# A change to a kernel

A Trainium2 kernel in raw Bass. Each change is traced through the code before it is run; then its result is given, and at the end why.

## The inputs

From the reference program:

~~~python
D_MODEL = 1024
BATCH = 1
SEQ = 1024
DEPTH = 1
DA_HEADS = 4
DA_HEAD_DIM = 64
DA_V_DIM = 2 * DA_HEAD_DIM
GLA_HEADS = 4
GLA_DK = 64
GLA_DV = 128
GLA_GATE_RANK = 16
GLA_TAU = 16.0
GLA_CHUNK = 64
MEM_LEN = 256
XA_HEADS = 4
XA_HEAD_DIM = 128
N_BRANCH = 3
PEER_HEADS = 8
PEER_N_KEYS = 128
PEER_N_EXPERTS = PEER_N_KEYS * PEER_N_KEYS
PEER_QDIM = 256
PEER_TOPK = 16
PEER_TOKEN_BLOCK = 128
Q_BLOCK = 128
RMS_EPS = 1e-6
D_IN_PROJ = (3 * DA_HEADS * 2 * DA_HEAD_DIM + 2 * GLA_HEADS * GLA_DK + 2 * GLA_HEADS * GLA_DV + GLA_GATE_RANK + XA_HEADS * XA_HEAD_DIM + N_BRANCH * D_MODEL)
kernel_name = "hybrid_diffattn_gla_memxattn_peer"
_drawn_inputs = setup_inputs
def setup_inputs(seed: int = 0) -> dict:
    key = jax.random.key(seed)
    ks = iter(jax.random.split(key, 32))
    L, D = DEPTH, D_MODEL
    f32 = jnp.float32
    def nrm(shape, scale):
        return jax.random.normal(next(ks), shape, f32) * scale
    def gain(shape):
        return 1.0 + 0.02 * jax.random.normal(next(ks), shape, f32)
    da_w = DA_HEADS * DA_V_DIM
    gla_w = GLA_HEADS * GLA_DV
    xa_w = XA_HEADS * XA_HEAD_DIM
    return {
        'x': nrm((BATCH, SEQ, D), 1.0),
        'mem': nrm((BATCH, MEM_LEN, D), 1.0),
        'mix_norm_w': gain((L, D)),
        'w_in': nrm((L, D, D_IN_PROJ), D ** -0.5),
        'da_q_norm_w': gain((L, DA_HEAD_DIM)),
        'da_k_norm_w': gain((L, DA_HEAD_DIM)),
        'da_lambda': nrm((L, 4, DA_HEAD_DIM), 0.1),
        'da_out_norm_w': gain((L, DA_V_DIM)),
        'gla_w_gate': nrm((L, GLA_GATE_RANK, GLA_HEADS * GLA_DK), GLA_GATE_RANK ** -0.5),
        'gla_b_gate': nrm((L, GLA_HEADS * GLA_DK), 0.01),
        'gla_out_norm_w': gain((L, GLA_DV)),
        'mem_norm_w': gain((L, D)),
        'w_mem_kv': nrm((L, D, 2 * xa_w), D ** -0.5),
        'xa_q_norm_w': gain((L, XA_HEAD_DIM)),
        'xa_k_norm_w': gain((L, XA_HEAD_DIM)),
        'w_br_da': nrm((L, da_w, D), da_w ** -0.5),
        'w_br_gla': nrm((L, gla_w, D), gla_w ** -0.5),
        'w_br_xa': nrm((L, xa_w, D), xa_w ** -0.5),
        'w_out': nrm((L, D, D), D ** -0.5),
        'ffn_norm_w': gain((L, D)),
        'peer_w_q': nrm((L, D, PEER_HEADS * PEER_QDIM), D ** -0.5),
        'peer_sub_keys': nrm((L, 2, PEER_N_KEYS, PEER_QDIM // 2), (PEER_QDIM // 2) ** -0.5),
        'peer_u': nrm((L, PEER_N_EXPERTS, D), D ** -0.5),
        'peer_v': nrm((L, PEER_N_EXPERTS, D), 0.1),
    }
def setup_inputs(seed=0):
    import zlib
    import numpy as np
    out = dict(_drawn_inputs(seed))
    spreads = {}
    factors = {'mix_norm_w': 3.014,
     'da_q_norm_w': 7.815,
     'da_k_norm_w': 6.785,
     'da_out_norm_w': 49.592,
     'gla_b_gate': 21.89,
     'gla_out_norm_w': 20.088,
     'mem_norm_w': 8.0,
     'xa_q_norm_w': 8.0,
     'xa_k_norm_w': 8.0,
     'ffn_norm_w': 58.279}
    for name, (base, spread) in spreads.items():
        noise = np.random.default_rng([zlib.crc32(name.encode()), seed]).standard_normal(out[name].shape)
        drawn = base * np.exp(spread * noise) if base else spread * noise
        out[name] = jnp.asarray(drawn.astype(out[name].dtype))
    for name, factor in factors.items():
        out[name] = (out[name] * factor).astype(out[name].dtype)
    return out
~~~

## The kernel

This version passes the check below. Parts that the changes do not touch are left out, as marked.

~~~python
from contextlib import ExitStack
import numpy as np
import concourse.bass as bass
from concourse import mybir
F32 = mybir.dt.float32
U32 = mybir.dt.uint32
ALU = mybir.AluOpType
ACT = mybir.ActivationFunctionType
AX = mybir.AxisListType.X
P = 128
HP = 64
D = 1024
SEQ = 1024
KC = D // P
NT = 2
T = NT * P
TILES = (2, 2, 2, 2)
STEPS = len(TILES)
EPS = 1e-6
DA_H, DA_D, DA_V = 4, 64, 128
GL_H, GL_K, GL_V, GL_R, GL_TAU = 4, 64, 128, 16, 16.0
CH = 64
SUB = 16
CLAMP = 60.0 * GL_TAU
XA_H, XA_D = 4, 128
HEADS, NKEY, TOPK = 8, 128, 16
LAM_INIT = 0.8 - 0.6 * 1.0
SLOPE = [2.0 ** (-8.0 * (h + 1) / DA_H) for h in range(DA_H)]
MASKED = -1.0e30
LOWEST = -3.0e38
WHOLE, SHORT = 4, 4
CAND = WHOLE * TOPK + (TOPK - WHOLE) * SHORT
C_DAQ, C_DAK, C_DAV = 0, 512, 1024
C_GQK, C_GV, C_GR, C_GG = 1536, 2048, 2560, 3072
C_XQ, C_GATE = 3088, 3600
HALF = 512
K_ID, K_TRI, K_RESET, K_IOTA, K_DIST, K_QS, K_ID2, K_END = 0, 128, 192, 448, 464, 1488, 1496, 1560
def constant_table():
    c = np.zeros((P, K_END), np.float32)
    p = np.arange(P)[:, None]
    c[:, K_ID:K_TRI] = np.eye(P)
    c[:, K_TRI:K_RESET] = (p % CH) <= np.arange(CH)[None]
    c[:, K_RESET:K_IOTA] = (np.arange(T) % CH != 0)[None]
    c[:, K_IOTA:K_DIST] = np.arange(TOPK)[None]
    dist = np.arange(SEQ)[None] - (SEQ - P) - p
    c[:, K_DIST:K_QS] = np.where(dist <= 0, dist, MASKED)
    c[:, K_QS:K_ID2] = [DA_D ** -0.5 / SLOPE[m // 2] for m in range(2 * DA_H)]
    c[:, K_ID2:K_END] = (p % HP) == np.arange(HP)[None]
    return c
def tiles(n):
    return TILES[n - 1] if n else NT
def ntok(n):
    return tiles(n) * P
def tile0(n):
    return sum(TILES[:n - 1])
def x_loads(n, t):
    return 1 + 2 * sum(tiles(m) > t for m in range(1, n)) + 1 if n else 1
def units(n):
    return [(t, h) for t in range(tiles(n)) for h in range(DA_H)]
def units_before(n):
    return DA_H * tile0(n)
RANKS = 6
def front(n):
    ts = range(tiles(n))
    return [("K", n), ("V", n)], [("KT", n, t) for t in ts], [("Q", n)], [("GQK", n)] + [("QT", n, t) for t in ts]
def places_of(n):
    if n == 0:
        return [("XT", 0, 0), ("XT", 0, 1), ("MK", 0), ("MV", 0), ("MKT", 0)] + [("XT", 1, t) for t in range(tiles(1))] + sum(front(1), [])
    ts = range(tiles(n))
    out = [("GG", n), ("GL", n), ("XQ", n), ("XQT", n)] + [("XS", n, t) for t in ts]
    for t in ts:
        out += [("XPT", n, t), ("XO", n, t)]
    last = len(units(n)) - 1
    for u in range(len(units(n))):
        out += [("S", n, u, 0), ("S", n, u, 1)]
        if u:
            out += [("WT", n, u - 1), ("OV", n, u - 1)]
    out += [("WT", n, last), ("OV", n, last)]
    out += [("GV", n), ("KD", n)] + [("AT", n, t) for t in ts]
    for c in range(ntok(n) // CH):
        out += [("GO", n, c), ("SU", n, c)]
    out += [("GR", n), ("OT", n, 0), ("OT", n, 1)]
    for hf in range(2):
        for b in range(3):
            out += [("GATE", n, hf, b), ("BR", n, hf, b)]
    out += [("WO", n, 0), ("WO", n, 1)] + [("X2T", n, t) for t in ts]
    out += [("WQ", n, 0), ("WQ", n, 1), ("SC", n, 0), ("WQ", n, 2), ("SC", n, 1)]
    if n < STEPS:
        out += [("XT", n + 1, t) for t in range(tiles(n + 1))]
    out += [("WQ", n, 3), ("SC", n, 2), ("SC", n, 3)]
    ranks = [[("R", n, t, i) for i in range(RANKS)] for t in ts]
    if n < STEPS:
        kv, kt, q, rest = front(n + 1)
        out += kv + ranks[0][:2] + kt + ranks[0][2:] + q
        return out + (ranks[1][:2] + rest + ranks[1][2:] if tiles(n) > 1 else rest)
    return out + sum(ranks, [])
NBANK = 3
JOBS = [job for n in range(STEPS + 1) for job in places_of(n) if job[0] != "R"]
PLACE = {job: (i % NBANK, i // NBANK) for i, job in enumerate(JOBS)}
W_BLOCKS = []
W_PARTS = {"rows": 4, "cols": 4, "two": 2}
W_WIDTH = 1024
def need(kind, at, job, how):
    W_BLOCKS.extend((kind, at, job, (how, i)) for i in range(W_PARTS[how]))
for _nb in range(2):
    need("mkv", _nb * HALF, (("MK", 0), ("MV", 0))[_nb], "rows")
for _n in range(1, STEPS + 1):
    if _n == 1:
        for _job, _at in (("K", C_DAK), ("V", C_DAV), ("Q", C_DAQ), ("GQK", C_GQK)):
            need("in", _at, (_job, 1), "cols" if _job == "GQK" else "rows")
    for _job, _at in (("XQ", C_XQ), ("GV", C_GV), ("GR", C_GR)):
        need("in", _at, (_job, _n), "rows")
# ... lines 113 to 120 left out
    if _n < STEPS:
        for _job, _at in (("K", C_DAK), ("V", C_DAV), ("Q", C_DAQ), ("GQK", C_GQK)):
            need("in", _at, (_job, _n + 1), "cols" if _job == "GQK" else "rows")
W_SLOTS = 5
W_AT = {(job, part): i for i, (_, _, job, (_, part)) in enumerate(W_BLOCKS)}
W_EARLY = [(job, part) for _, _, job, (how, part) in W_BLOCKS if part + 1 < W_PARTS[how]]
W_STORED = {}
for _kind, _at, _, _part in W_BLOCKS:
    W_STORED.setdefault((_kind, _at, _part), len(W_STORED))
def weight_blocks(arrays):
    out = np.empty((len(W_STORED), P, W_WIDTH), np.float32)
    for (kind, at, (how, i)), b in W_STORED.items():
        w = arrays[kind].reshape(-1, P, arrays[kind].shape[1]).transpose(1, 0, 2)[:, :, at:at + HALF]
        parts = W_PARTS[how]
        if how == "rows":
            w = w[:, i * KC // parts:(i + 1) * KC // parts, :]
        else:
            w = w[:, :, i * HALF // parts:(i + 1) * HALF // parts]
        out[b] = w.reshape(P, W_WIDTH)
    return out
NORMS = [("MK", 0)] + [(what, n) for n in range(1, STEPS + 1) for what in ("K", "Q", "XQ", "DA", "GLA")]
NB = HEADS * TOPK
PAIRS = NB // 2
DIAGS, QS = 3, 4
ROWS = 8
KV_ROWS, KV_UNTIL = 4, 0.72
EXTRA = W_SLOTS // 2 + KV_ROWS
GATHERS = SEQ // P * NB
STEP_OF_TILE = [n for n in range(1, STEPS + 1) for _ in range(tiles(n))]
def step_of(g):
    return STEP_OF_TILE[g // NB]
def pair0(n):
    return PAIRS * tile0(n)
def kv_step(i):
    return STEP_OF_TILE[2 * i]
def row_buffers(g):
    n = step_of(g)
    if n == STEPS:
        return [*range(ROWS, ROWS + EXTRA), *range(ROWS)]
    share = (g - 2 * pair0(n)) / (tiles(n) * NB)
    kv = [ROWS + i for i in range(KV_ROWS) if kv_step(i) > n + 2 or kv_step(i) == n + 2 and share < KV_UNTIL]
    return list(range(ROWS)) + kv
def ring():
    slot, before, use, had = [], [], [], {}
    order = []
    for g in range(GATHERS):
        may = row_buffers(g)
        if g and step_of(g) == STEPS and step_of(g - 1) < STEPS:
            order = [i for i in may if i not in order] + [i for i in order if i in may]
        else:
            order = [i for i in order if i in may] + [i for i in may if i not in order]
        i = order.pop(0)
        order.append(i)
        before.append(had[i][0] if i in had else None)
        use.append(had[i][1] + 1 if i in had else 1)
        slot.append(i)
        had[i] = (g, use[g])
    return slot, before, use
SLOT, SLOT_BEFORE, SLOT_USE = ring()
def kv_released(n):
    mine = [ROWS + i for i in range(KV_ROWS) if kv_step(i) == n]
    g = [g for g in range(GATHERS) if SLOT[g] in mine and step_of(g) < STEPS]
    return g[-1] // 2 + 1 if g else 0
SPAN = {"GQK": 14, "QT": 1, "GG": 2, "GL": 2, "XQ": 14, "XQT": 3, "XS": 3, "XPT": 3, "XO": 3, "S": 3.3, "WT": 1, "OV": 3, "GV": 30, "KD": 3,
        "AT": 5, "GO": 2, "SU": 2, "GR": 14, "OT": 3, "GATE": 15, "BR": 8, "WO": 14, "X2T": 4, "WQ": 15, "SC": 5, "XT": 2,
        "K": 14, "V": 14, "Q": 14, "KT": 1, "R": 6}
BEFORE, SINCE = {}, {}
LAST_RANK = 8 if TILES[-1] > 1 else 0
BY_TOKENS = ("GQK", "XQ", "GV", "GR", "GATE", "BR", "WO", "WQ", "SC", "K", "V", "Q", "OT", "GO", "SU")
def spread():
    places = [p for n in range(STEPS + 1) for p in places_of(n)]
    def span(p):
        return SPAN[p[0]] * (tiles(p[1]) / NT if p[0] in BY_TOKENS else 1)
    starts = [places.index(("R", m, 1, 0) if tiles(m) > 1 else ("R", m, 0, RANKS - 1)) for m in range(1, STEPS + 1)]
    for p in places[:starts[0]]:
        BEFORE[p] = SINCE[p] = 0
    for m, (at, end) in enumerate(zip(starts, starts[1:] + [len(places)])):
        total = sum(span(p) for p in places[at:end])
        first = pair0(m + 1)
        count = tiles(m + 1) * PAIRS if m + 1 < STEPS else LAST_RANK
        so_far = 0
        for p in places[at:end]:
            SINCE[p] = first + count * so_far / total
            so_far += span(p)
            BEFORE[p] = first + count * so_far / total
    for m in range(1, STEPS + 1):
        if tiles(m) == 1:
            SINCE["R", m, 0, RANKS - 1] = BEFORE["R", m, 0, RANKS - 1] = pair0(m)
spread()
class Picks:
    def __init__(self, slot):
        self.slot, self.done = slot, 0
    def upto(self, job, share=1.0):
        target = int(SINCE[job] + (BEFORE[job] - SINCE[job]) * share + 0.001)
        while self.done < target:
            self.slot(self.done)
            self.done += 1
    def rest(self):
        while self.done < GATHERS // 2:
            self.slot(self.done)
            self.done += 1
def build(nc, a):
    with ExitStack() as ctx:
        def sb(name, shape, dt=F32):
            return ctx.enter_context(nc.sbuf_tensor(name, shape, dt))
        def sem(name):
            return ctx.enter_context(nc.semaphore(name))
        consts = sb("consts", [P, K_END])
        ident = consts[:, K_ID:K_TRI]
        tri = consts[:, K_TRI:K_RESET]
        reset = consts[:, K_RESET:K_IOTA]
        iota = consts[:, K_IOTA:K_DIST]
        dist = consts[:, K_DIST:K_QS]
        qscale = consts[:, K_QS:K_ID2]
        ident2 = consts[:, K_ID2:K_END]
        eps = sb("eps", [P, 1])
        w_cols = sb("w_cols", [P, 2, KC])
        w_q64 = sb("w_q64", [P, DA_D])
        w_qs = sb("w_qs", [P, 2 * DA_H, DA_D])
        w_k64 = sb("w_k64", [P, DA_D])
        w_dao = sb("w_dao", [P, DA_V])
        w_glo = sb("w_glo", [P, GL_V])
        w_xq = sb("w_xq", [P, XA_D])
        w_xk = sb("w_xk", [P, XA_D])
        w_ffn = sb("w_ffn", [P, D])
        lam = sb("lam", [P, 4])
        b_gate = sb("b_gate", [P, 2])
        w_gate = sb("w_gate", [GL_R, GL_H * GL_K])
        w_gg = sb("w_gg", [P, KC, GL_R])
        keysT = sb("keysT", [P, 2, NKEY])
        mkT = sb("mkT", [P, XA_H, T])
        mv = sb("mv", [P, NT, XA_H * XA_D])
        kv = sb("kv", [P, SEQ // P, 2, 512])
        state = sb("state", [P, GL_H, GL_V])
        W = sb("W", [P, W_SLOTS, W_WIDTH])
        xs = sb("xs", [P, NT, D])
        xnT = sb("xnT", [P, KC, T])
        oT_xa = sb("oT_xa", [P, 4, T])
# ... lines 259 to 261 left out
        st2 = sb("st2", [P, 8])
        hs = sb("hs", [P, 3, 16])
        small = sb("small", [P, 32])
        rowbuf = sb("rowbuf", [P, ROWS, 2 * D])
# ... lines 266 to 271 left out
        AREA = 6144
        arena = sb("arena", [P, AREA])
        def parts(x, *shape):
            names = "abcd"[:len(shape)]
            if len(shape) == 1:
                return x
            return x.rearrange(f"p ({' '.join(names)}) -> p {' '.join(names)}", **{c: s for c, s in zip(names[1:], shape[1:])})
        def area(at, *shape):
            assert at + int(np.prod(shape)) <= AREA
            return parts(arena[:, at:at + int(np.prod(shape))], *shape)
# ... lines 282 to 289 left out
        def gqk(n):
            return area(0, 4, ntok(n))
        def gb(n):
            return area(1024, 2, ntok(n))
# ... lines 294 to 302 left out
        def soft(n):
            return area(3072, 2, ntok(n))
        def gqi(n):
            return area(1536, 2, ntok(n))
        def gqt(n):
            return area(2048, 2, ntok(n))
        def gkt(n):
            return area(2560, 2, ntok(n) // CH, CH // SUB * CH)
        def gkd(n):
            return area(4608, 2, ntok(n))
# ... lines 313 to 317 left out
        def merged(n):
            return area(0, KC, ntok(n))
        def sg(n):
            return area(2048, 4, ntok(n))
        def tmp(n):
            return area(3072, 4, ntok(n))
# ... lines 324 to 335 left out
        bank = [ctx.enter_context(nc.psum_tensor(f"bank{i}", [P, 1024], F32)) for i in range(NBANK)]
        acc = ctx.enter_context(nc.psum_tensor("acc", [P, D], F32))
# ... lines 338 to 350 left out
        xhat_ready = sem("xhat_ready")
        hn_sq = sem("hn_sq")
        hn_ss = sem("hn_ss")
        hn_rt = sem("hn_rt")
        hn_done = sem("hn_done")
# ... lines 356 to 382 left out
        def claim(eng, job):
            b, n = PLACE[job]
            if n:
                eng.wait_ge(bank_free[b], n)
            return bank[b], bank_full[b]
        def filled(job):
            b, n = PLACE[job]
            return bank_full[b], n + 1
        def evacuated(job):
            b, n = PLACE[job]
            return bank_free[b], n + 1
        def free_sem(job):
            return bank_free[PLACE[job][0]]
        def view(job, *shape):
            return parts(bank[PLACE[job][0]][:, 0:int(np.prod(shape))], *shape)
        def w_slot(job, part=0):
            i = W_AT[job, part]
            k = {"rows": 2, "cols": KC, "two": 4}[W_BLOCKS[i][3][0]]
            return parts(W[:, i % W_SLOTS, :], k, W_WIDTH // k), w_in[i % W_SLOTS], 16 * (i // W_SLOTS + 1)
        def norm_no(what, n):
            return NORMS.index((what, n)) + 1
        block = ctx.enter_context(nc.Block())
        CONST_LOADS = [
# ... lines 406 to 414 left out
        N_CONST = 16 * len(CONST_LOADS)
# ... lines 416 to 421 left out
        def _(sp):
            for t in range(NT):
                sp.dma_start(xs[:, t, :], mem_tiles[t]).then_inc(x_in[t], 16)
            for dst, src in CONST_LOADS:
                sp.dma_start(dst, src).then_inc(consts_in, 16)
            loaded = [0]
            def load_blocks(last_job):
                end = max(i for i, block in enumerate(W_BLOCKS) if block[2] == last_job) + 1
                for i in range(loaded[0], end):
                    kind, col, job, (how, part) = W_BLOCKS[i]
                    if i >= W_SLOTS:
                        _, _, was, (was_how, was_part) = W_BLOCKS[i - W_SLOTS]
                        if was_part + 1 == W_PARTS[was_how]:
                            sp.wait_ge(*filled(was))
                        else:
                            sp.wait_ge(w_part_used, W_EARLY.index((was, was_part)) + 1)
                    dst = W[:, i % W_SLOTS, :]
                    sp.dma_start(dst, a["w_blocks"][W_STORED[kind, col, (how, part)]]).then_inc(w_in[i % W_SLOTS], 16)
                loaded[0] = end
            def load_x(n):
                for t in range(tiles(n)):
                    sp.dma_start(xs[:, t, :], x_tiles[tile0(n) + t]).then_inc(x_in[t], 16)
            def load_xr(n, t):
                g = tile0(n) + t
                if g >= NT:
                    sp.wait_ge(dot_done, NB * (g - NT + 1))
                sp.wait_ge(x2_out[g % NT], 16 * (g // NT + 1))
                for j in range(2):
                    for h in range(2):
                        sp.dma_start(xr[HP * h:HP * (h + 1), g % NT, j, :], x2_halves[g, j]).then_inc(xr_in[g % NT], 16)
            load_blocks(("MV", 0))
            sp.wait_ge(*filled(("XT", 0, 1)))
            load_x(1)
            load_blocks(("GQK", 1))
            for n in range(1, STEPS + 1):
                load_blocks(("GATE", n, 0, 0))
# ... lines 458 to 473 left out
                if n < STEPS:
                    load_blocks(("GQK", n + 1))
                if tiles(n) > 1:
                    load_xr(n, 1)
# ... lines 478 to 480 left out
            def gather(g):
                if SLOT_BEFORE[g] is not None:
                    pool.wait_ge(rows_added, SLOT_BEFORE[g] // 2 + 1)
                pool.indirect_dma_start(rows[SLOT[g]], None, a["peer_uv"],
                                        bass.IndirectOffsetOnAxis(ap=idx[:, g // NB % NT, g % NB:g % NB + 1], axis=0)).then_inc(landed[SLOT[g]], 16)
            def x1_back(g):
                pool.wait_ge(x1_out, 16 * tile0(STEP_OF_TILE[g] + 1))
                if g:
                    pool.wait_ge(y_out, 16 * g)
                pool.dma_start(fin[:, :], y_tiles[g]).then_inc(fin_in, 16)
            def store(g):
                pool.wait_ge(y_ready, g + 1)
                pool.dma_start(y_tiles[g], fin[:, :]).then_inc(y_out, 16)
# ... lines 494 to 505 left out
        def _(pe):
            def token_major(job, out_of):
                ps, full = claim(pe, job)
                for part in range(4):
                    w, s, v = w_slot(job, part)
                    pe.wait_ge(s, v)
                    for t in range(tiles(job[1])):
                        if part or t:
                            picks.upto(job, (2 * part + t) / 8)
                        for k in range(2):
                            mm = pe.matmul(ps[:, t * HALF:(t + 1) * HALF], out_of[:, 2 * part + k, t * P:(t + 1) * P], w[:, k, :],
                                           start=part == 0 and k == 0, stop=part == 3 and k == 1)
                    mm.then_inc(full if part == 3 else w_part_used, 1)
                picks.upto(job)
            def channel_major(job, rhs):
                nk = ntok(job[1])
                ps, full = claim(pe, job)
                for c in range(4):
                    w, s, v = w_slot(job, c)
                    pe.wait_ge(s, v)
                    if c:
                        picks.upto(job, c / 4)
                    for k in range(KC):
                        mm = pe.matmul(ps[:, c * nk:(c + 1) * nk], w[:, k, :], rhs[:, k, 0:nk], start=k == 0, stop=k == KC - 1)
                    mm.then_inc(full if c == 3 else w_part_used, 1)
                picks.upto(job)
            def turn(job, blocks, after):
                picks.upto(job)
                ps, full = claim(pe, job)
                for w in after:
                    pe.wait_ge(*w)
                for i, src in enumerate(blocks):
                    mm = pe.transpose(ps[:, i * P:(i + 1) * P], src, ident)
                mm.then_inc(full, 1)
            def turn_x(n):
                for t in range(tiles(n)):
                    turn(("XT", n, t), [xs[:, t, k * P:(k + 1) * P] for k in range(KC)], [(xhat_ready, (NT + tile0(n) if n else 0) + t + 1)])
            def project_front(n):
                pe.wait_ge(*evacuated(("XT", n, tiles(n) - 1)))
# ... lines 545 to 550 left out
                if n > 2:
                    catch_up(n - 2)
                channel_major(("GQK", n), xnT)
                for t in range(tiles(n)):
                    turn(("QT", n, t), [qn[:, t, 2 * h:2 * h + 2, :].rearrange("p a b -> p (a b)") for h in range(DA_H)],
# ... lines 556 to 589 left out
            def diff_attention(n):
# ... lines 591 to 605 left out
                def values(u):
                    t, h = us[u]
                    nb = tile0(n) + t + 1
                    turn(("WT", n, u), [pw[:, u % 2, k * P:(k + 1) * P] for k in range(nb)],
                         [(wgt_ready, units_before(n) + u + 1)])
                    picks.upto(("OV", n, u))
                    ps, full = claim(pe, ("OV", n, u))
                    pe.wait_ge(*evacuated(("WT", n, u)))
                    for k in range(nb):
                        mm = pe.matmul(ps[:, 0:P], wT[:, k * P:(k + 1) * P], kv[:, k, 1, h * DA_V:(h + 1) * DA_V], start=k == 0, stop=k == nb - 1)
                    mm.then_inc(full, 1)
                for u in range(len(us)):
                    scores(u)
                    if u:
                        values(u - 1)
                values(len(us) - 1)
            def gla(n):
                token_major(("GV", n), xnT)
# ... lines 624 to 637 left out
                for c in range(ntok(n) // CH):
# ... lines 639 to 642 left out
                    if c == 0:
                        pe.wait_ge(*evacuated(("KD", n)))
                        pe.wait_ge(*evacuated(("GV", n)))
                        pe.wait_ge(*(evacuated(("SU", n - 1, ntok(n - 1) // CH - 1)) if n > 1 else (state_zero, 1)))
                    else:
                        pe.wait_ge(*evacuated(("SU", n, c - 1)))
                    pe.wait_ge(*evacuated(("AT", n, t)))
# ... lines 650 to 662 left out
            def merge(n):
# ... lines 664 to 666 left out
                for hf in range(2):
                    for b in range(3):
                        nk = ntok(n)
                        channel_major(("GATE", n, hf, b), xnT)
                        ps, full = claim(pe, ("BR", n, hf, b))
                        pe.wait_ge(*evacuated(("OT", n, b) if b < 2 else ("XO", n, tiles(n) - 1)))
                        for c in range(4):
                            w, s, v = w_slot(("BR", n, hf, b), c // 2)
# ... lines 675 to 687 left out
            def route(n):
                for t in range(tiles(n)):
                    turn(("X2T", n, t), [xn2[:, t, k * P:(k + 1) * P] for k in range(KC)], [(xn2_ready, tile0(n) + t + 1)])
                def score(j):
                    picks.upto(("SC", n, j))
                    ps, full = claim(pe, ("SC", n, j))
                    pe.wait_ge(*evacuated(("WQ", n, j)))
                    for t in range(tiles(n)):
                        for i in range(4):
                            at = i * ntok(n) + t * P
                            mm = pe.matmul(ps[:, (4 * t + i) * NKEY:(4 * t + i + 1) * NKEY], qp[:, j % 2, at:at + P],
                                           keysT[:, i % 2, :], start=True, stop=True)
                    mm.then_inc(full, 1)
# ... lines 701 to 707 left out
                score(3)
            def add(c):
                if c % PAIRS == 0 and c:
                    pe.wait_ge(y_ready, c // PAIRS)
                pe.wait_ge(diag_ready, c + 1)
                for h in range(2):
                    for j in range(2):
                        v = rows[SLOT[2 * c + j]]
                        mm = pe.matmul(acc[HP * j:HP * (j + 1), h * HALF:(h + 1) * HALF], diag[:, c % DIAGS, j, :], v[:, D + h * HALF:D + (h + 1) * HALF],
                                       start=c % PAIRS == 0, stop=c % PAIRS == PAIRS - 1)
                mm.then_inc(rows_added, 1)
            def slot(c):
                if c != pair0(step_of(2 * c)):
                    add(c - 1)
            def catch_up(n):
                add(pair0(n + 1) - 1)
            picks = Picks(slot)
            pe.wait_ge(consts_in, N_CONST)
            for n in range(STEPS + 1):
                if n == 0:
                    turn_x(0)
                    pe.wait_ge(*evacuated(("XT", n, 1)))
                    token_major(("MK", 0), xnT)
                    token_major(("MV", 0), xnT)
                    turn(("MKT", 0), [xq[:, t, h, :] for h in range(XA_H) for t in range(NT)], [(hn_done, 1)])
                    turn_x(1)
                    project_front(1)
                    continue
                project(n)
                memory_attention(n)
                diff_attention(n)
                gla(n)
                merge(n)
                route(n)
                if n < STEPS:
                    project_front(n + 1)
            picks.upto(("R", STEPS, 0, RANKS - 1))
            catch_up(STEPS - 1)
            picks.rest()
            catch_up(STEPS)
        @block.scalar
        def _(act):
            own = [0]
            def after(ins):
                own[0] += 1
                ins.then_inc(act_own, 1)
                act.wait_ge(act_own, own[0])
            def copy(job, dst, *shape):
                picks.upto(job)
                act.wait_ge(*filled(job))
                act.activation(dst, view(job, *shape), ACT.Copy).then_inc(free_sem(job), 1)
            def norm_rows(ready, squares):
                for t, wait in enumerate(ready):
                    act.wait_ge(*wait)
                    after(act.activation(squares, xs[:, t, :], ACT.Square, accum_out=st2[:, t:t + 1]))
                k = len(ready)
                act.activation(st2[:, 2:2 + k], st2[:, 0:k], ACT.Sqrt, scale=1.0 / D, bias=eps[:, 0:1]).then_inc(norm_sq, 1)
            def norm_heads(no, job, src, ready, groups, width, squares=sq):
                picks.upto(job)
                act.wait_ge(*ready)
                if no > 1:
                    act.wait_ge(hn_ss, no - 1)
                act.activation(squares, src, ACT.Square).then_inc(hn_sq, 1)
                act.wait_ge(hn_ss, no)
                act.activation(hs[:, 1, 0:groups], hs[:, 0, 0:groups], ACT.Sqrt, scale=1.0 / width, bias=eps[:, 0:1]).then_inc(hn_rt, 1)
            def square_x(n):
                if n:
                    act.wait_ge(*filled(("MV", 0) if n == 1 else ("GATE", n - 1, 1, 2)))
                norm_rows([(x_in[t], 16 * x_loads(n, t)) for t in range(tiles(n))], xnT[:, 0:4, :].rearrange("p a b -> p (a b)"))
            def scale_x(n):
                act.wait_ge(norm_rs, n + 1)
                for t in range(tiles(n)):
                    act.activation(xs[:, t, :], xs[:, t, :], ACT.Copy, scale=st2[:, 4 + t:5 + t]).then_inc(xhat_ready, 1)
            def project_front(n):
                k = tiles(n)
                norm_heads(norm_no("K", n), ("K", n), view(("K", n), HALF * k), filled(("K", n)), 8 * k, DA_D, sq_front)
                g = tile0(n)
                if kv_released(n):
                    act.wait_ge(rows_added, kv_released(n))
                copy(("V", n), kv[:, g:g + k, 1, :], k, HALF)
                if n > 1:
                    ranked(n - 1, 0)
                for t in range(k):
                    copy(("KT", n, t), kv[:, g + t, 0, :].rearrange("p (h s) -> p h s", h=DA_H), DA_H, P)
                norm_heads(norm_no("Q", n), ("Q", n), view(("Q", n), HALF * k), filled(("Q", n)), 8 * k, DA_D, sq_front)
                if n > 1:
                    gelu(pair0(n - 1))
                if n > 1 and tiles(n - 1) > 1:
                    ranked(n - 1, 1)
                else:
                    copy(("GQK", n), gqk(n).rearrange("p a b -> p (a b)"), 4 * ntok(n))
                for t in range(k):
                    copy(("QT", n, t), qT[:, :, t * P:(t + 1) * P], DA_H, P)
                if n > 1 and tiles(n - 1) > 1:
                    picks.upto(("R", n - 1, 1, RANKS - 1))
                    act.wait_ge(route_done, tile0(n))
                    copy(("GQK", n), gqk(n).rearrange("p a b -> p (a b)"), 4 * ntok(n))
            def project(n):
                picks.upto(("GG", n))
                act.wait_ge(*filled(("GG", n)))
                act.activation(ggT[:, 0:ntok(n)], view(("GG", n), ntok(n))[0:GL_R, :], ACT.Copy).then_inc(free_sem(("GG", n)), 1)
                picks.upto(("GL", n))
                act.wait_ge(*filled(("GL", n)))
                for hp in range(2):
                    ins = act.activation(gb(n)[:, hp, :], view(("GL", n), 2, ntok(n))[:, hp, :], ACT.Identity, bias=b_gate[:, hp:hp + 1])
                ins.then_inc(free_sem(("GL", n)), 1)
                act.wait_ge(*evacuated(("GL", n)))
                ln = soft(n).rearrange("p a b -> p (a b)")
                after(act.activation(ln, gb(n).rearrange("p a b -> p (a b)"), ACT.Abs))
                after(act.activation(ln, ln, ACT.Exp, scale=-1.0))
                act.activation(ln, ln, ACT.Ln, bias=1.0).then_inc(gla_ln, 1)
                norm_heads(norm_no("XQ", n), ("XQ", n), view(("XQ", n), HALF * tiles(n)), filled(("XQ", n)), 4 * tiles(n), XA_D)
            def gla_prepare(n):
# ... lines 821 to 848 left out
            def diff_attention(n):
                us = units(n)
                def exps(u):
                    t, h = us[u]
                    cols = (tile0(n) + t + 1) * P
                    for m in range(2):
# ... lines 855 to 860 left out
                        if m == 1 and u:
                            act.wait_ge(wgt_ready, units_before(n) + u)
                        dst = pw[:, u % 2, 0:cols] if m == 0 else p1[:, 0:cols]
                        act.activation(dst, view(job, cols), ACT.Exp, scale=SLOPE[h], bias=small[:, 14 + 2 * (u % 2) + m:15 + 2 * (u % 2) + m],
                                       accum_out=small[:, 18 + 2 * (u % 2) + m:19 + 2 * (u % 2) + m]).then_inc(free_sem(job), 1)
                def evacuate(u):
                    t, h = us[u]
                    cols = (tile0(n) + t + 1) * P
                    copy(("WT", n, u), wT[:, 0:cols], cols)
                for u in range(len(us)):
                    exps(u)
                    if u:
                        evacuate(u - 1)
                evacuate(len(us) - 1)
            def gla(n):
                norm_heads(norm_no("DA", n), ("GV", n), oda[:, 0:tiles(n), :, :].rearrange("p a b c -> p (a b c)"), evacuated(("OV", n, len(units(n)) - 1)), 4 * tiles(n), DA_V)
                copy(("GV", n), gv[:, 0:tiles(n), :].rearrange("p a b -> p (a b)"), HALF * tiles(n))
                copy(("KD", n), kdT[:, 0:tiles(n), :, :].rearrange("p a b c -> p (a b c)"), 256 * tiles(n))
                for c in range(ntok(n) // CH):
                    t, c2 = c // 2, c % 2
                    tok = slice(CH * c2, CH * (c2 + 1))
                    job = ("GO", n, c)
                    picks.upto(job)
                    act.wait_ge(*filled(job))
                    act.activation(ogl[tok, t, :, :].rearrange("p a b -> p (a b)"), view(job, 512)[tok, :], ACT.Copy).then_inc(free_sem(job), 1)
# ... lines 886 to 905 left out
                def scores(j):
                    if j:
                        act.wait_ge(top_done, 4 * (n - 1) + j)
                    copy(("SC", n, j), sc[:, 0:tiles(n), :, :].rearrange("p a b c -> p (a b c)"), 512 * tiles(n))
# ... lines 910 to 921 left out
            def ranked(n, t):
                picks.upto(("R", n, t, 1))
                act.wait_ge(sm_arg, tile0(n) + t + 1)
                act.activation(bf[:, 4, :, :].rearrange("p a b -> p (a b)"), bf[:, 4, :, :].rearrange("p a b -> p (a b)"), ACT.Exp).then_inc(sm_exp, 1)
            def gelu(c):
                act.wait_ge(dot_done, 2 * c + 2)
                act.activation(acts[:, c % QS, :], dots[:, c % QS, :], ACT.Gelu).then_inc(gelu_done, 1)
            def slot(c):
                if c + 1 < pair0(step_of(2 * c) + 1):
                    gelu(c + 1)
            picks = Picks(slot)
            act.wait_ge(const_ready, 1)
            act.activation(lam[:, 2:4], lam[:, 0:2], ACT.Exp).then_inc(lam_exp, 1)
            for n in range(STEPS + 1):
                if n == 0:
                    square_x(0)
                    scale_x(0)
                    norm_heads(1, ("MK", 0), view(("MK", 0), 1024), filled(("MK", 0)), 8, XA_D)
                    copy(("MV", 0), mv[:, :, :].rearrange("p a b -> p (a b)"), 1024)
                    copy(("MKT", 0), mkT[:, :, :].rearrange("p a b -> p (a b)"), 1024)
                    square_x(1)
                    scale_x(1)
                    project_front(1)
                    continue
                project(n)
                memory_attention(n)
                diff_attention(n)
                gla_prepare(n)
                gla(n)
                merge(n)
                route(n)
                if n < STEPS:
                    project_front(n + 1)
            ranked(STEPS, 0)
            picks.upto(("R", STEPS, 0, RANKS - 1))
            gelu(pair0(STEPS))
            if tiles(STEPS) > 1:
                ranked(STEPS, 1)
            picks.rest()
        @block.vector
        def _(dve):
            own = [0]
            def after(ins):
                own[0] += 1
                ins.then_inc(dve_own, 1)
                dve.wait_ge(dve_own, own[0])
            def flat(x):
                names = "abcd"[:len(x.shape) - 1]
                return x.rearrange(f"p {' '.join(names)} -> p ({' '.join(names)})")
            def wide(x, *shape):
                return x.broadcast_to([x.shape[0], *shape])
            def norm_rows(no, k):
                dve.wait_ge(norm_sq, no)
                ins = dve.reciprocal(st2[:, 4:4 + k], st2[:, 2:2 + k])
                return ins
            def norm_heads(no, src, dst, groups, width, weight, release=None, squares=sq):
                if release is not None:
                    picks.upto(release)
                dve.wait_ge(hn_sq, no)
                dve.tensor_reduce(hs[:, 0, 0:groups], squares.rearrange("p (g d) -> p g d", d=width), AX, ALU.add).then_inc(hn_ss, 1)
                dve.wait_ge(hn_rt, no)
                after(dve.reciprocal(hs[:, 2, 0:groups], hs[:, 1, 0:groups]))
                ins = dve.tensor_tensor(dst, src, wide(hs[:, 2, 0:groups].unsqueeze(2), groups, width), ALU.mult)
                if release is not None:
                    ins.then_inc(free_sem(release), 1)
                    dve.wait_ge(*evacuated(release))
                else:
                    after(ins)
                dve.tensor_tensor(weight[0](dst), weight[0](dst), weight[1], ALU.mult).then_inc(hn_done, 1)
            def grouped(x):
                return x
            def by_tile(x):
                return x.rearrange("p (t g) d -> p t g d", g=2 * DA_H)
            def heads_of(x):
                return x.rearrange("p a b c -> p (a b) c")
            def take_x(n):
                for t in range(tiles(n)):
                    job = ("XT", n, t)
                    picks.upto(job)
                    dve.wait_ge(*filled(job))
                    dve.tensor_tensor(xnT[:, :, t * P:(t + 1) * P], view(job, KC, P), wide(w_cols[:, min(n, 1), :].unsqueeze(2), KC, P),
                                      ALU.mult).then_inc(free_sem(job), 1)
            def keys(n):
                k = tiles(n)
                norm_heads(norm_no("K", n), view(("K", n), 8 * k, DA_D), heads_of(kn[:, 0:k, :, :]), 8 * k, DA_D,
                           (grouped, wide(w_k64[:, :].unsqueeze(1), 8 * k, DA_D)), ("K", n), sq_front)
            def queries(n):
                picks.upto(("Q", n))
                k = tiles(n)
                dve.wait_ge(*filled(("KT", n, k - 1)))
                norm_heads(norm_no("Q", n), view(("Q", n), 8 * k, DA_D), heads_of(qn[:, 0:k, :, :]), 8 * k, DA_D,
                           (by_tile, wide(w_qs[:, :, :].unsqueeze(1), k, 2 * DA_H, DA_D)), ("Q", n), sq_front)
            def project(n):
                picks.upto(("GL", n))
                dve.wait_ge(gla_ln, n)
                after(dve.scalar_tensor_tensor(flat(soft(n)), flat(gb(n)), 0.0, flat(soft(n)), ALU.min, ALU.subtract))
                for hp in range(2):
                    ins = dve.tensor_tensor_scan(gb(n)[:, hp, :], reset[:, 0:ntok(n)], soft(n)[:, hp, :], 0.0, ALU.mult, ALU.add)
                after(ins)
                k = tiles(n)
                norm_heads(norm_no("XQ", n), view(("XQ", n), 4 * k, XA_D), heads_of(xq[:, 0:k, :, :]), 4 * k, XA_D,
                           (grouped, wide(w_xq[:, :].unsqueeze(1), 4 * k, XA_D)), ("XQ", n))
            def gla_prepare(n):
                dve.wait_ge(*evacuated(("OV", n, len(units(n)) - 1)))
                blocks = gb(n).rearrange("p a (i s) -> p (a i) s", s=SUB)
                ref = blocks[:, :, SUB // 2]
                dve.tensor_tensor(gqt(n).rearrange("p a (i s) -> p (a i) s", s=SUB), blocks,
                                  wide(ref.unsqueeze(2), 2 * ntok(n) // SUB, SUB), ALU.subtract)
                chunks = gb(n).rearrange("p a (c s) -> p a c s", s=CH)
                for hp in range(2):
# ... lines 1032 to 1050 left out
            def memory_attention(n):
                for t in range(tiles(n)):
                    job = ("XS", n, t)
                    picks.upto(job)
                    dve.wait_ge(*filled(job))
                    after(dve.tensor_reduce(small[:, 0:4], view(job, XA_H, T), AX, ALU.max))
                    dve.tensor_scalar(small[:, 4:8], small[:, 0:4], -XA_D ** -0.5, None, ALU.mult).then_inc(xmax_ready, 1)
                    if t:
                        picks.upto(("XO", n, 0))
                    dve.wait_ge(*evacuated(job))
                    after(dve.reciprocal(small[:, 8:12], small[:, 8:12]))
                    dve.tensor_tensor(px, px, wide(small[:, 8:12].unsqueeze(2), XA_H, T), ALU.mult).then_inc(px_ready, 1)
            def diff_attention(n):
                us = units(n)
                def maxima(u):
# ... lines 1066 to 1068 left out
                    for m in range(2):
# ... lines 1070 to 1074 left out
                        after(dve.tensor_tensor_reduce(out=ps, in0=ps, in1=dist[:, SEQ - P - g * P:SEQ - P - g * P + cols], scale=1.0, scalar=LOWEST,
                                                       op0=ALU.add, op1=ALU.max, accum_out=small[:, 22 + i:23 + i]))
                        dve.tensor_scalar(small[:, 14 + i:15 + i], small[:, 22 + i:23 + i], -SLOPE[h], None, ALU.mult).then_inc(smax_ready, 1)
                def combine(u):
                    t, h = us[u]
                    cols = (tile0(n) + t + 1) * P
                    z = 18 + 2 * (u % 2)
                    dve.wait_ge(*evacuated(("S", n, u, 0)))
                    dve.wait_ge(*evacuated(("S", n, u, 1)))
                    after(dve.reciprocal(small[:, z:z + 2], small[:, z:z + 2]))
                    after(dve.tensor_scalar(p1[:, 0:cols], p1[:, 0:cols], small[:, z + 1:z + 2], lam[:, 0:1], ALU.mult, ALU.mult))
                    w = pw[:, u % 2, 0:cols]
                    dve.scalar_tensor_tensor(w, w, small[:, z:z + 1], p1[:, 0:cols], ALU.mult, ALU.add).then_inc(wgt_ready, 1)
                def values(u):
                    t, h = us[u]
                    job = ("OV", n, u)
                    picks.upto(job)
                    dve.wait_ge(*filled(job))
                    dve.tensor_copy(oda[:, t, h, :], view(job, P)).then_inc(free_sem(job), 1)
                for u in range(len(us)):
                    maxima(u)
                    if u:
                        values(u - 1)
                    combine(u)
                values(len(us) - 1)
            def gla(n):
                picks.upto(("GV", n))
# ... lines 1102 to 1116 left out
                for c in range(ntok(n) // CH):
# ... lines 1118 to 1120 left out
                    for h in range(GL_H):
                        i = ntok(n) // CH * (h // 2) + c
                        rows = slice(GL_K * (h % 2), GL_K * (h % 2 + 1))
                        ins = dve.scalar_tensor_tensor(state[rows, h, :], state[rows, h, :], gebl[rows, i:i + 1], view(job, 2, GL_V)[rows, h // 2, :],
                                                       ALU.mult, ALU.add)
                    ins.then_inc(free_sem(job), 1)
                    dve.wait_ge(*evacuated(job))
            def merge(n):
# ... lines 1129 to 1139 left out
                for hf in range(2):
                    m = flat(merged(n)[:, 4 * hf:4 * hf + 4, :])
                    for b in range(3):
# ... lines 1143 to 1146 left out
                        dve.wait_ge(*filled(job))
                        dve.tensor_tensor(m if b == 0 else flat(tmp(n)), view(job, 4 * ntok(n)), flat(sg(n)), ALU.mult).then_inc(free_sem(job), 1)
                        dve.wait_ge(*evacuated(job))
                        if b:
                            ins = dve.tensor_tensor(m, m, flat(tmp(n)), ALU.add)
                            if (hf, b) == (1, 2):
                                ins.then_inc(merged_ready, 1)
                            else:
                                after(ins)
                for t in range(k):
                    dve.wait_ge(x_in[t], 16 * (x_loads(n, t) + 1))
                for nb in range(2):
# ... lines 1159 to 1161 left out
                    x = xs[:, 0:k, nb * HALF:(nb + 1) * HALF]
                    dve.tensor_tensor(x, view(job, k, HALF), x, ALU.add).then_inc(free_sem(job), 1)
            def top16(values, best, where, between=()):
                for step in range(2):
# ... lines 1166 to 1178 left out
            def route(n):
# ... lines 1180 to 1184 left out
                for j in range(4):
# ... lines 1186 to 1192 left out
                    top16([sc[:, t, i, :] for t, i in rows], [tv[:, t, 4 * j + i, :] for t, i in rows], [ti[:, t, 4 * j + i, :] for t, i in rows],
                          [(order[j], 0.4), (order[j], 0.8)] if j < 2 else [])
                    dve.memset(st2[:, 7:8], 0.0).then_inc(top_done, 1)
                if n < STEPS:
                    keys(n + 1)
                rank(n, 0)
                if n < STEPS:
                    queries(n + 1)
                picks.upto(("R", n, 0, RANKS - 1))
                if n > 1:
                    finish(tile0(n) - 1)
# ... lines 1204 to 1206 left out
            def rank(n, t):
                g = tile0(n) + t
                def part(i):
                    picks.upto(("R", n, t, i))
                part(0)
                v = tv[:, t, :, :].rearrange("p (h two) k -> p h two k", two=2)
                dve.tensor_tensor(cand[:, :, 0:WHOLE * TOPK].rearrange("p h (a b) -> p h a b", b=TOPK),
                                  wide(v[:, :, 0, 0:WHOLE].unsqueeze(3), HEADS, WHOLE, TOPK), wide(v[:, :, 1, :].unsqueeze(2), HEADS, WHOLE, TOPK), ALU.add)
                after(dve.tensor_tensor(cand[:, :, WHOLE * TOPK:].rearrange("p h (a b) -> p h a b", b=SHORT),
                                        wide(v[:, :, 0, WHOLE:].unsqueeze(3), HEADS, TOPK - WHOLE, SHORT),
                                        wide(v[:, :, 1, 0:SHORT].unsqueeze(2), HEADS, TOPK - WHOLE, SHORT), ALU.add))
                pos = flat(bj[:, 0, :, :])
                top16([cand[:, h, :] for h in range(HEADS)], [bv[:, h, :] for h in range(HEADS)], [bj[:, 0, h, :] for h in range(HEADS)])
# ... lines 1220 to 1231 left out
                after(dve.scalar_tensor_tensor(flat(bf[:, 0, :, :]), flat(bf[:, 1, :, :]), float(WHOLE - WHOLE * TOPK // SHORT), flat(bf[:, 0, :, :]),
                                               ALU.add, ALU.max))
                after(dve.scalar_tensor_tensor(flat(bf[:, 1, :, :]), flat(bf[:, 5, :, :]), float(WHOLE * TOPK), flat(bf[:, 3, :, :]), ALU.is_lt, ALU.mult))
                after(dve.tensor_tensor(flat(bf[:, 1, :, :]), flat(bf[:, 1, :, :]), flat(bf[:, 2, :, :]), ALU.add))
                key = tif.rearrange("p (h two) k -> p h two k", two=2)
                for s in range(2):
                    for half in range(2):
# ... lines 1239 to 1243 left out
                        after(dve.tensor_tensor(hot, hot, wide(key[:, hh, s, :].unsqueeze(2), HEADS // 2, TOPK, TOPK), ALU.mult))
                        ins = dve.tensor_reduce(flat(bf[:, 2 + s, hh, :]), hot.rearrange("p h a b -> p (h a) b"), AX, ALU.add)
                        after(ins)
                part(5)
                for j in range(2):
                    for h in range(2):
                        i1, i2 = (flat(bf[HP * j:HP * (j + 1), w, :, :]).rearrange("p (i a) -> p a i", a=2)[:, h, :] for w in (2, 3))
                        dve.scalar_tensor_tensor(idx[HP * h:HP * (h + 1), g % NT, :].rearrange("p (i j) -> p j i", j=2)[:, j, :], i1, float(NKEY), i2,
                                                 ALU.mult, ALU.add)
                dve.wait_ge(sm_exp, g + 1)
                after(dve.tensor_reduce(bf[:, 6, :, 0], bf[:, 4, :, :], AX, ALU.add))
                after(dve.reciprocal(bf[:, 6, :, 1], bf[:, 6, :, 0]))
                for j in range(2):
# ... lines 1257 to 1263 left out
            def dot(c):
                t = c // PAIRS % NT
                if c % PAIRS == 0:
                    dve.wait_ge(xr_in[t], 64 * (c // PAIRS // NT + 1))
                for j in range(2):
                    g = 2 * c + j
                    u = rows[SLOT[g]][:, 0:D]
                    dve.wait_ge(landed[SLOT[g]], 16 * SLOT_USE[g])
                    dve.tensor_tensor_reduce(out=u, in0=u, in1=xr[:, t, j, :], scale=1.0, scalar=0.0, op0=ALU.mult, op1=ALU.add,
                                             accum_out=dots[:, c % QS, j:j + 1]).then_inc(dot_done, 1)
            def weigh(c):
                dve.wait_ge(gelu_done, c + 1)
                if c >= DIAGS:
                    dve.wait_ge(rows_added, c - DIAGS + 1)
                at = 2 * (c % PAIRS)
                for j in range(2):
                    ins = dve.tensor_scalar(diag[:, c % DIAGS, j, :], ident2, acts[:, c % QS, j:j + 1],
                                            gw[:, c // PAIRS % NT, at + j:at + j + 1], ALU.mult, ALU.mult)
                ins.then_inc(diag_ready, 1)
            def begin(n):
                dot(pair0(n))
            def slot(c):
                if c % PAIRS == 1 and c > pair0(step_of(2 * c)) + 1:
                    finish(c // PAIRS - 1)
                weigh(c)
                if c + 1 < pair0(step_of(2 * c) + 1):
                    dot(c + 1)
            def finish(g):
                dve.wait_ge(fin_in, 16 * (g + 1))
                dve.wait_ge(rows_added, (g + 1) * PAIRS)
                dve.tensor_tensor(fin[:, :], acc[:, :], fin[:, :], ALU.add).then_inc(y_ready, 1)
            picks = Picks(slot)
            dve.memset(eps[:, :], EPS)
# ... lines 1297 to 1300 left out
            for i in range(2):
                x, z = lam_in[:, 2 * i * DA_D:(2 * i + 1) * DA_D], lam_in[:, (2 * i + 1) * DA_D:(2 * i + 2) * DA_D]
                ins = dve.tensor_tensor_reduce(out=x, in0=x, in1=z, scale=1.0, scalar=0.0, op0=ALU.mult, op1=ALU.add, accum_out=lam[:, i:i + 1])
            ins.then_inc(const_ready, 1)
            dve.wait_ge(lam_exp, 1)
            after(dve.tensor_tensor(lam[:, 1:2], lam[:, 3:4], lam[:, 2:3], ALU.subtract))
            after(dve.tensor_scalar(lam[:, 0:1], lam[:, 1:2], -LAM_INIT, None, ALU.add))
            for n in range(STEPS + 1):
                if n == 0:
# ... lines 1310 to 1326 left out
def kernel(x, mem, mix_norm_w, w_in, da_q_norm_w, da_k_norm_w, da_lambda, da_out_norm_w,
# ... lines 1328 to 1331 left out
    def cols(w):
        return np.ascontiguousarray(np.asarray(w).reshape(-1, P).T)
# ... lines 1334 to 1350 left out
    for name, v in arrays.items():
        feed[f"in_{name}"] = np.ascontiguousarray(v)
        args[name] = nc.dram_tensor(f"in_{name}", v.shape, mybir.dt.from_np(v.dtype), kind="ExternalInput").ap()
    args["y"] = nc.dram_tensor("out_y", (SEQ, D), F32, kind="ExternalOutput").ap()
    args["x2"] = nc.dram_tensor("x2", (SEQ, D), F32, kind="Internal").ap()
# ... lines 1356 to 1359 left out
~~~

## The check

Each version is built for the chip and then run in the instruction-level simulator with its race detector on. The run must end, and the outputs must be finite and agree with the reference within bounds. A version can fail by a data race, a semaphore race, a deadlock, NaN or inf, wrong values, a read of memory that it has not written, or a refusal by the build. The simulator fills memory that was never written with NaN and refuses most reads of bytes that still belong to an earlier tile. The race detector takes semaphore waits and drains, with what follows from them, as order. Queue order serves between TensorE's matmuls and transposes, except in the row-tile case below; on another engine it does not order a compute instruction's write after an earlier compute instruction's read, whatever the distance. It also counts as data races, when nothing orders them, two engines on one PSUM bank and 32-partition quadrant, reads included; two matmuls from different row tiles of one tiling mode into one bank and quadrant; and two Pool instructions in which different Q7 cores both read or both write the same 16 partitions, the cores being counted from each operand's start partition. A wait on an engine's compute instruction covers its earlier compute instructions. Most reads of SBUF or PSUM bytes last written under another tensor's name are refused, padding included.

## Change 1, to the kernel above

~~~diff
--- before.py
+++ after.py
@@ -14,7 +14,7 @@
 KC = D // P
 NT = 2
 T = NT * P
-TILES = (2, 2, 2, 2)
+TILES = (1, 2, 2, 2, 1)
 STEPS = len(TILES)
 EPS = 1e-6
 DA_H, DA_D, DA_V = 4, 64, 128
@@ -767,7 +767,7 @@
                 act.wait_ge(*ready)
                 if no > 1:
                     act.wait_ge(hn_ss, no - 1)
-                act.activation(squares, src, ACT.Square).then_inc(hn_sq, 1)
+                act.activation(squares[:, 0:groups * width], src, ACT.Square).then_inc(hn_sq, 1)
                 act.wait_ge(hn_ss, no)
                 act.activation(hs[:, 1, 0:groups], hs[:, 0, 0:groups], ACT.Sqrt, scale=1.0 / width, bias=eps[:, 0:1]).then_inc(hn_rt, 1)
             def square_x(n):
@@ -978,7 +978,7 @@
                 if release is not None:
                     picks.upto(release)
                 dve.wait_ge(hn_sq, no)
-                dve.tensor_reduce(hs[:, 0, 0:groups], squares.rearrange("p (g d) -> p g d", d=width), AX, ALU.add).then_inc(hn_ss, 1)
+                dve.tensor_reduce(hs[:, 0, 0:groups], squares[:, 0:groups * width].rearrange("p (g d) -> p g d", d=width), AX, ALU.add).then_inc(hn_ss, 1)
                 dve.wait_ge(hn_rt, no)
                 after(dve.reciprocal(hs[:, 2, 0:groups], hs[:, 1, 0:groups]))
                 ins = dve.tensor_tensor(dst, src, wide(hs[:, 2, 0:groups].unsqueeze(2), groups, width), ALU.mult)
~~~

### Trace

1. The diff, hunk by hunk.
   - `TILES = (1, 2, 2, 2, 1)`: STEPS becomes 5. This alters `tile0`, `pair0`, `places_of`, `PLACE`, `W_BLOCKS`, `spread()`, the gather ring, and the loop trips of SP, PE, ACT and DVE.
   - ACT `norm_heads`: the Square now writes `squares[:, 0:groups * width]`; semaphore `hn_sq` is unchanged.
   - DVE `norm_heads`: the reduce reads the same slice; `hn_ss` is unchanged.

2. Are the slices consistent? For ("K", 1), `groups` is 8 and `width` is 64, so 512 columns. ACT's `src` is `view(("K", 1), HALF * 1)`, also 512. XQ has 4 groups of 128, again 512. MK has 8 of 128, so 1024. Writer and reader agree, and DVE still waits `hn_sq, no`. The reduce never reaches the unwritten half.

3. Do the `x_in` counts survive a one-tile first step? `x_loads(1, 0)` is 1+0+1 = 2, for mem and then `load_x(1)`. For n=2, `x_loads(2, 0)` is 1+2+1 = 4 and `x_loads(2, 1)` is 1+0+1 = 2. Tile slot 1 has only the mem load before step 2, so 32 is right. The reload inside step n is on lines left out.

4. Can rows overlaid on kv be overwritten too soon? STEP_OF_TILE is [1,2,2,3,3,4,4,5], so `kv_step(0..3)` is 1,2,3,4. Row 2 spans kv tiles 4 and 5; the first of them is written in step 3. The V copy waits `rows_added, kv_released(n)`, which covers that row's earlier gathers. The gather-side waits for the last step are partly left out.

5. Where do step 1's pairs now start? With `tiles(1) == 1`, `starts[0]` is the place ("R", 1, 0, 5). In `places_of(1)` the tail is `kv + ranks[0][:2] + kt + ranks[0][2:] + q`, then `rest`. So ("Q", 2) follows ("R", 1, 0, 5) and lies inside the window. With two tiles the window began at ("R", m, 1, 0), after Q.

6. The window ends before ("R", 2, 1, 0). Its spans:
   - R 6, Q 14, GQK 14, two QT 2: 36.
   - GG, GL, XQ, XQT, XS, XPT, XO: 39.
   - Eight units: 52.8+8+24 = 84.8.
   - GV, KD, AT: 43; four GO/SU pairs: 16; GR and OT: 20.
   - GATE and BR: 138; WO and X2T: 36; WQ, SC and XT: 84.
   - Front 3: K, V 28, R 36, KT 2, Q 14: 80.

   The total is 576.8. `first` is 0 and `count` is 64, so `SINCE[("Q", 2)]` is about 0.67 and `BEFORE[("Q", 2)]` is 64*20/576.8, about 2.22. The closing loop of `spread` resets only the R place, to `pair0(1)` = 0. Q keeps 2.22.

7. What does ACT do there? In `project_front(2)` it runs `norm_heads(norm_no("Q", n), ("Q", n), ...)`, whose first line is `picks.upto(job)`: target 2. `slot(0)` tests 1 < `pair0(2)` = 64 and calls `gelu(1)`, which does `act.wait_ge(dot_done, 4)`. The line `gelu(pair0(n - 1))`, that is `gelu(0)`, stands after this `norm_heads` call. ACT is therefore stopped before `gelu(0)` is issued.

8. Can DVE bring `dot_done` to 4? Each `dot` gives 2 increments. In `route(1)`, after `rank(1, 0)`, `queries(2)` starts with `picks.upto(("Q", n))`. Its `slot(0)` runs `weigh(0)` first, with `dve.wait_ge(gelu_done, 1)`, and only then `dot(1)`. The only printed increment of `gelu_done` is in `gelu`. The place of `begin(1)` is on a line left out, but even an early `begin` supplies only `dot(0)`, so `dot_done` is at most 2.

9. Could another order escape? Both queues stop in program order. ACT needs `dot(1)`, behind `weigh(0)` on DVE; `weigh(0)` needs a `gelu`, and ACT is blocked at its first. Gathers and the PE feed neither count: `rows_added` does not move `dot_done` or `gelu_done`. The Trainium skill describes the engines as separate instruction streams meeting only through semaphores, and an unsatisfiable set of waits as a hang.

10. Would the middle trips show the same? Steps 2 to 4 have two tiles, so their windows open after Q and `gelu(pair0)` precedes the first slot. For step 5 the count is `LAST_RANK = 0`, with `gelu(pair0(STEPS))` before `picks.rest()`. Only the one-tile first step is broken.

11. Weighing: the norm slices close. The cycle between `gelu(1)` and `weigh(0)` follows from printed lines on every schedule, at the front of step 2. No printed shape or assertion points to an earlier build refusal. The forecast is a deadlock.

Verdict before the run: it deadlocks (chance of passing: 4 in 100).

### Result

The version deadlocked.

~~~text
DeadlockException: Deadlock detected!
simulate(): machine quiescent with 43 timeline(s) still parked — deadlock:
  core 0 I-1099: parked on SemWait { wait: SyncWait { sync_type: semaphore, id: 165, ant_name: Some("rows_added"), wait_mode: sem_ge_imm, wait_value: Some(1), wait_reg: None }, receive_overhead_ns: 8 }
  core 0 I-13363: parked on SemWait { wait: SyncWait { sync_type: semaphore, id: 162, ant_name: Some("dot_done"), wait_mode: sem_ge_imm, wait_value: Some(4), wait_reg: None }, receive_overhead_ns: 8 }
  core 0 I-15644: parked on SemWait { wait: SyncWait { sync_type: semaphore, id: 163, ant_name: Some("gelu_done"), wait_mode: sem_ge_imm, wait_value: Some(1), wait_reg: None }, receive_overhead_ns: 7 }
[cut]
~~~

## Trying a fix

Steps 5 to 8 found it. The wait `dot_done` 4 is ACT's in `gelu(1)`; `gelu_done` 1 is DVE's in `weigh(0)`; `rows_added` 1 follows. A one-tile step's window must open after `("Q", m + 1)`, so both engines keep `gelu(0)` and `dot(0)` ahead of `slot(0)`.

~~~diff
--- before.py
+++ after.py
@@ -192,5 +192,5 @@
     def span(p):
         return SPAN[p[0]] * (tiles(p[1]) / NT if p[0] in BY_TOKENS else 1)
-    starts = [places.index(("R", m, 1, 0) if tiles(m) > 1 else ("R", m, 0, RANKS - 1)) for m in range(1, STEPS + 1)]
+    starts = [places.index(("R", m, 1, 0) if tiles(m) > 1 else ("GQK", m + 1) if m < STEPS else ("R", m, 0, RANKS - 1)) for m in range(1, STEPS + 1)]
     for p in places[:starts[0]]:
         BEFORE[p] = SINCE[p] = 0
~~~

`("Q", 2)` now gets 0 picks, and the first slot comes at `("GQK", 2)`, after `gelu(0)` on ACT. On DVE `begin(1)` likely follows `queries(2)` before any pick. The window keeps 64 pairs, now over 556.8, and still ends before `("R", 2, 1, 0)`. V(3) still comes after share 0.72 of it. The risk is a second fault in left-out last-step waits or one-tile buffers; a pass is more likely than not. Chance of passing: 73 in 100.

The patched version passed the check.

The pass confirms that no slot is owed before `gelu(0)` and `dot(0)`; the patched version was not run on a chip. The patch cures the fault and moves the two picks owed at `("Q", 2)` to later places. "must open after" is too strong: `dot(0)` and `gelu(0)` issued ahead of the Q pick would also break the cycle, and step 5 has no next Q. The place of `begin(1)` was a guess. No other printed place needs mending.

## Why change 1 failed

With `TILES = (2, 2, 2, 2)` each window opened at `("R", m, 1, 0)`, the first rank place of the second tile, which `places_of` puts after the next step's Q where there is a next step. That protected the order: no pick was owed at Q from the new window, so the first `gelu` and `dot` of a step were ahead of its first slot.

The deciding rule comes from the code: in-order queues whose waits form a cycle. The Trainium skill's page on debugging hangs lists an unsatisfiable set of semaphore waits as a cause of hangs, so a chip would hang too.

The trace in hindsight. The forecast was right. Steps 7 and 8 decided it: `gelu(1)` ahead of `gelu(0)` on ACT, `weigh(0)` ahead of `dot(1)` on DVE. The printed waits are the two values those steps derived. The window total of 576.8 and the target of 2 at Q hold on a recount.

Step 4 rested partly on left-out lines, since the mapping of rows onto kv is not printed. Step 8 named the unseen place of `begin(1)` and showed that it cannot matter: `dot(0)` alone brings `dot_done` to 2. The pass of the patched version, which keeps the new tile split and both norm slices, agrees that the trace left no second fault unfound.

To carry over. When a change moves where interleaved work may begin, as a new tile split does here, find on each engine the first place whose target passes the window's first pair. Check there that the priming calls (`dot(0)` and `gelu(0)` here) are issued before the first slot that depends on them.
